# A change to a kernel

A Trainium2 kernel in raw Bass. Each change is traced through the code before it is run; then its result is given, and at the end why.

## The inputs

From the reference program:

~~~python
D_MODEL = 1024
BATCH = 1
SEQ = 256
DEPTH = 2
N_A = DEPTH // 2
N_B = DEPTH - N_A
D_FF = 2816
LRU_WIDTH = D_MODEL
LRU_BLOCKS = 4
LRU_BW = LRU_WIDTH // LRU_BLOCKS
CONV_W = 4
LRU_C = 8.0
N_HEADS = 16
HEAD_DIM = 64
D_ATTN = N_HEADS * HEAD_DIM
Q_BLOCK = 128
EPS = 1e-6
GRID_W = 64
CTX_LEN = 256
FOUR_GROUPS = 4
FOUR_GC = D_MODEL // 8
FOUR_WIDTH = FOUR_GROUPS * FOUR_GC
NA_HEADS = 8
NA_HEAD_DIM = D_MODEL // 16
NA_WIDTH = NA_HEADS * NA_HEAD_DIM
NA_WIN_ROWS = 8
NA_WIN_COLS = 16
POOL_SIZES = (2, 4, 8, 16)
POOL_GC = D_MODEL // len(POOL_SIZES)
MLP_HIDDEN = 4 * D_MODEL
N_MOD = 6
RMS_EPS = 1e-6
N_EVEN = (DEPTH + 1) // 2
N_ODD = DEPTH // 2
_drawn_inputs = setup_inputs
def setup_inputs(seed=0):
    out = dict(first_inputs(seed))
    for name, value in second_inputs(seed + 1).items():
        if name != "x":
            out[name + "_2"] = value
    return out
def setup_inputs(seed=0):
    import zlib
    import numpy as np
    out = dict(_drawn_inputs(seed))
    spreads = {}
    factors = {'ffn1_norm': 8.0,
     'mix_norm': 4.568,
     'a_b_r': 8.0,
     'a_b_i': 8.0,
     'kv_norm': 5.112,
     'k_norm': 8.0,
     'q_norm': 8.0,
     'ffn2_norm': 8.0,
     'norm1_g_2': 7.466,
     'norm2_g_2': 14.7,
     'q_norm_g_2': 24.853,
     'k_norm_g_2': 8.0,
     'rpb_2': 64.0,
     'pool_scale_2': 28.168}
    for name, (base, spread) in spreads.items():
        noise = np.random.default_rng([zlib.crc32(name.encode()), seed]).standard_normal(out[name].shape)
        drawn = base * np.exp(spread * noise) if base else spread * noise
        out[name] = __import__('jax').numpy.asarray(drawn.astype(out[name].dtype))
    for name, factor in factors.items():
        out[name] = (out[name] * factor).astype(out[name].dtype)
    return out
~~~

## The kernel

This version passes the check below. Parts that the changes do not touch are left out, as marked.

~~~python
from contextlib import ExitStack
import numpy as np
from concourse import bass, mybir
F32 = mybir.dt.float32
F32R = mybir.dt.float32r
ALU = mybir.AluOpType
ACT = mybir.ActivationFunctionType
AX_X = mybir.AxisListType.X
P = 128
D = 1024
T = 256
NC = D // P
FF = 2816
FFS = FF // P
MLP = 4096
MLS = MLP // P // 2
CONV = 4
HD = 64
EPS = 1e-6
NMOD = 6
BIG = -1e30
UNIT = 1024
RING = 8
AHEAD = 5
FFU = 4 * FFS + 2
MODG = 6
PHASES = [("ffn0", FFU), ("rec", 8), ("gate", 8), ("r", 2), ("i", 2), ("wout", 8), ("ffn1", FFU),
          ("k", 8), ("v", 8), ("ffn2", FFU), ("q", 8), ("wo", 8), ("ffn3", FFU),
          ("fq2", 8), ("k2", 4), ("v2", 4), ("four", 2), ("woe", 8), ("mlp0", 4 * MLS),
          ("pool", 2), ("mlp1", 4 * MLS)]
AT = {}
_n = 0
for _name, _count in PHASES:
    AT[_name] = _n
    _n += _count
UNITS = _n
assert UNITS % RING == 0
SMALL = ["ffn1_0", "ffn1_1", "mix_0", "mix_1", "kv", "ffn2_0", "ffn2_1", "n1_0", "n1_1", "n2_0", "n2_1",
         "cw0", "cw1", "cw2", "cw3", "cb", "br", "bi", "lam", "pscale"]
COL = {n: NC * i for i, n in enumerate(SMALL)}
# ... lines 41 to 44 left out
NSMALL = COL["kg"] + 4
CC = {"ident": 0, "ones": 128, "tri": 256, "headsum": 384, "stick": 512, "colmask": 896, "headbc": 960}
NCONST = CC["headbc"] + NC * P
NLATE = 1024 + 2 * P
STICK = T + P
TABW = 4 * 6 * HD
TY = {n: NC * i for i, n in enumerate(["cond", "cond2", "negabs", "e", "den", "q", "q2", "poly", "sp8", "nsp8", "relu",
                                       "G1", "Gc", "G2", "H1", "H2", "Gp", "na"])}
OPS = {n: i for i, n in enumerate("ffn0 mix0 y ffn1 kv ffn2 mix1 att ffn3 even mixed mlp0 pooled mlp1".split())}
ACC = {n: i for i, n in enumerate("ffn0 rec gate r i wout ffn1 k v ffn2 q wo ffn3 fq2 k2 v2 woe mlp0 pool mlp1".split())}
RD = {n: i for i, n in enumerate("ffn0 rec gate wout ffn1 k v ffn2 q wo ffn3 fq2 k2 v2 woe mlp0 pool mlp1".split())}
NORMS = "start ffn0 wout ffn1 ctx ffn2 wo ffn3 woe mlp0 pool".split()
NRM = {n: i for i, n in enumerate(NORMS)}
HN = {"k": 0, "q": 1, "q2": 2, "k2": 3}
HNP = {"k": 0, "q": 4, "q2": 8, "k2": 10}
HEAD_BANK = {"k": 0, "q": 4, "q2": 4, "k2": 5}
STEPS = {"ffn0": 0, "ffn1": FFS, "ffn2": 2 * FFS, "ffn3": 3 * FFS, "mlp0": 4 * FFS, "mlp1": 4 * FFS + MLS}
class Signals:
    def __init__(self, sem):
        self.params_in = sem("params_in")
        self.consts_in = sem("consts_in")
        self.x_in = sem("x_in")
        self.ctx_in = sem("ctx_in")
        self.late_in = sem("late_in")
# ... lines 69 to 155 left out
def build(nc, stream, x_in, ctx_in, small, consts, late, cnt, tab, out):
    with ExitStack() as es:
        def sb(name, cols, dt=F32):
            return es.enter_context(nc.sbuf_tensor(name, [P, cols], dt))
        raw = sb("raw", RING * UNIT)
        w_hi = sb("w_hi", RING * UNIT, F32R)
        w_lo = sb("w_lo", RING * UNIT, F32R)
        x_t = sb("x", NC * T)
        u_hi_t = sb("u_hi", NC * 2 * T, F32R)
        u_lo_t = sb("u_lo", NC * 2 * T, F32R)
# ... lines 166 to 176 left out
        psum = es.enter_context(nc.psum_tensor("psum", [P, 8, 512], F32))
        x = x_t[:, :].rearrange("p (k t) -> p k t", k=NC)
        u_hi = u_hi_t[:, :].rearrange("p (k t) -> p k t", k=NC)
        u_lo = u_lo_t[:, :].rearrange("p (k t) -> p k t", k=NC)
# ... lines 181 to 198 left out
        def ck(t, k=NC):
            return t[:, :].rearrange("p (k t) -> p k t", k=k)
        def col(name, k=0, n=1):
            return prm[:, COL[name] + k:COL[name] + k + n]
        def ty(name, k=0, n=1):
            return tiny[:, TY[name] + k:TY[name] + k + n]
        def half(b):
            return slice(b * 512, (b + 1) * 512)
        def bank2(b):
            return psum[:, b, :].rearrange("p (k t) -> p k t", k=2)
        def over2(row):
            return row.unsqueeze(1).broadcast_to([P, 2, T])
        def sem(name):
            return es.enter_context(nc.semaphore(name))
        S = Signals(sem)
        raw_landed = [sem(f"raw_landed{n}") for n in range(RING // 2)]
        tab_in = [sem(f"tab_in{n}") for n in range(2)]
        block = es.enter_context(nc.Block())
        @block.sync
        def _(sp):
            sp.dma_start(prm[:, :], small).then_inc(S.params_in, 16)
            sp.dma_start(x_t[:, :], x_in).then_inc(S.x_in, 16)
            def load(pair, src, i=0):
                slot = pair % (RING // 2)
                sp.dma_start(raw[:, 2 * slot * UNIT:2 * (slot + 1) * UNIT], src).then_inc(raw_landed[slot], 16)
            for pair in range(RING // 2):
                load(pair, stream[pair])
                if pair == 0:
                    sp.dma_start(cst[:, :], consts).then_inc(S.consts_in, 16)
            with sp.Fori(1, UNITS // RING) as i:
                for slot in range(RING // 2):
                    sp.wait_ge(S.lo_ready, RING * i + 2 * slot + 2 - RING)
                    load(slot, stream[i * (RING // 2) + slot])
            sp.wait_ge(S.out_done, 4 * 16)
        @block.gpsimd
        def _(pool):
            gp = nc.gpsimd
            def sum_squares(n):
                for b in range(1, 4):
                    pool.wait_ge(S.sq_ready, 4 * n + b + 1)
                    if b > 1:
                        pool.wait_ge(S.pool_sum, 3 * n + b - 1)
                    a = buf[4][:, half(0)]
                    gp.tensor_tensor(a, a, buf[4][:, half(b)], ALU.add).then_inc(S.pool_sum, 1)
                pool.wait_ge(S.pool_sum, 3 * n + 3)
                gp.tensor_tensor(buf[4][:, 0:T], buf[4][:, 0:T], buf[4][:, T:2 * T], ALU.add).then_inc(S.ssq_ready, 1)
            for n, name in enumerate(NORMS):
                if name == "ctx":
                    pool.dma_start(buf[3][:, :], ctx_in).then_inc(S.ctx_in, 16)
                if name == "woe":
                    pool.wait_ge(S.acc_ready, 4 * ACC["ffn3"] + 4)
                    pool.dma_start(buf5[:, 0:NLATE], late).then_inc(S.late_in, 16)
                    pool.wait_ge(S.v2_turned, 4)
                    pool.dma_start(buf[2][:, 0:TABW], tab[0]).then_inc(tab_in[0], 16)
                    pool.wait_ge(S.mixed_lo, 4)
                    pool.dma_start(buf[4][:, 0:TABW], tab[1]).then_inc(tab_in[1], 16)
                    pool.wait_ge(S.normed, HNP["k2"] + 4)
                    pool.dma_start(cst[:, CC["headbc"]:CC["headbc"] + 4 * T], cnt).then_inc(S.cnt_in, 16)
                sum_squares(n)
        @block.scalar
        def _(act):
            sc = nc.scalar
            nxt = [0]
            def split_hi(c, i=0):
                slot = c % RING
                act.wait_ge(raw_landed[slot // 2], 16 * (c // RING + 1 + i))
                if c >= RING or not isinstance(i, int):
                    act.wait_ge(S.unit_used, RING * i + c - RING + 2)
                u = slice(slot * UNIT, (slot + 1) * UNIT)
                sc.activation(w_hi[:, u], raw[:, u], ACT.Copy).then_inc(S.hi_ready, 1)
            def pump_to(last):
                while nxt[0] <= min(last, UNITS - 1):
                    split_hi(nxt[0])
                    nxt[0] += 1
            def x_updated(name, b):
                if name == "start":
                    act.wait_ge(S.x_in, 16)
                    act.wait_ge(S.params_in, 16)
                else:
                    act.wait_ge(S.acc_read, 4 * RD[name] + b + 1)
            def square(n, src, b):
                if b == 0 and n:
                    act.wait_ge(S.ms_psum, n)
                sc.activation(buf[4][:, half(b)], src[:, half(b)], ACT.Square).then_inc(S.sq_ready, 1)
            def root(n):
                act.wait_ge(S.ms_ready, n + 1)
                sc.activation(root_t[:, 0:T], ms[:, 0:T], ACT.Sqrt).then_inc(S.root_ready, 1)
            def gain_operand(gain, name, norm=True):
                for b in range(4):
                    x_updated(name, b)
                    for k in (2 * b, 2 * b + 1):
                        sc.activation(u_hi[:, k, 0:T], x[:, k, :], ACT.Identity, scale=col(gain, k))\
                          .then_inc(S.operand_hi, 1)
                    if norm:
                        square(NRM[name], x_t, b)
                if norm:
                    root(NRM[name])
            def norm_only(name):
                for b in range(4):
                    x_updated(name, b)
                    square(NRM[name], x_t, b)
                root(NRM[name])
            def buffer_operand(src, ready, base=0):
                for b in range(4):
                    act.wait_ge(ready, base + b + 1)
                    sc.activation(u_hi[:, 2 * b:2 * b + 2, 0:T], ck(src)[:, 2 * b:2 * b + 2, :], ACT.Copy)\
                      .then_inc(S.operand_hi, 2)
            def swiglu(name):
                c0, h0, g0 = AT[name], STEPS[name], MODG * int(name[3])
                assert nxt[0] == c0 + AHEAD
                def copy_rows(g):
                    act.wait_ge(S.mod_rows, g + 1)
                    if not isinstance(g, int) or g:
                        act.wait_ge(S.mod_turned, g)
                    sc.activation(mod_rows, psum[0:4, 6, :], ACT.Copy).then_inc(S.mod_copied, 1)
                def hidden(j, par, c, i=0, n_units=4):
                    act.wait_ge(S.up_scaled, h0 + j + 1)
                    sc.activation(sil, t2[:, 0:T], ACT.Silu).then_inc(S.gated, 1)
                    split_hi(c, i)
                    if n_units > 1:
                        split_hi(c + 1, i)
                    act.wait_ge(S.hid_f32, h0 + j + 1)
                    sc.activation(hid_hi[:, par, 0:T], h32[:, 0:T], ACT.Copy).then_inc(S.hid_hi_ready, 1)
                    for n in range(2, n_units):
                        split_hi(c + n, i)
                for n in range(5):
                    split_hi(c0 + n + AHEAD)
                with act.Fori(0, (FFS - 2) // 4) as i:
                    for s in range(4):
                        hidden(4 * i + s, s % 2, c0 + 5 + 4 * s + AHEAD, 2 * i)
                        if s == 1:
                            copy_rows(g0 + i)
                hidden(FFS - 2, 0, c0 + FFU - 5 + AHEAD)
                hidden(FFS - 1, 1, c0 + FFU - 1 + AHEAD, n_units=1)
                copy_rows(g0 + MODG - 1)
                nxt[0] = c0 + FFU + AHEAD
            def sqrelu(name):
                c0, h0 = AT[name], STEPS[name]
                assert nxt[0] == c0 + AHEAD
                def hidden(j, par):
                    act.wait_ge(S.hid_f32, h0 + j + 1)
                    sc.activation(hid_hi[:, par, :], h32, ACT.Copy).then_inc(S.hid_hi_ready, 1)
                pump_to(c0 + 1 + AHEAD)
                with act.Fori(0, (MLS - 2) // 2) as i:
                    for s in range(2):
                        c = c0 + 2 + 4 * s + AHEAD
                        split_hi(c, i)
                        split_hi(c + 1, i)
                        hidden(2 * i + s, s)
                        split_hi(c + 2, i)
                        split_hi(c + 3, i)
                nxt[0] = c0 + 4 * MLS - 6 + AHEAD
                pump_to(c0 + 4 * MLS - 5 + AHEAD)
                hidden(MLS - 2, 0)
                pump_to(c0 + 4 * MLS - 3 + AHEAD)
                hidden(MLS - 1, 1)
                pump_to(c0 + 4 * MLS - 1 + AHEAD)
            def head_norm(name, t, pieces, w):
                for b in range(pieces):
                    act.wait_ge(S.acc_read, 4 * RD["fq2" if name == "q2" else name] + b + 1 + (2 if name == "q2" else 0))
                    sc.activation(buf[4][:, half(b)], t[:, half(b)], ACT.Square).then_inc(S.head_sq, 1)
            def head_root(name, w):
                act.wait_ge(S.head_ms, HN[name] + 1)
                sc.activation(root_t[0:16, 0:w], ms[0:16, 0:w], ACT.Sqrt).then_inc(S.head_root, 1)
            act.wait_ge(S.params_in, 16)
            sc.activation(ty("cond", n=16), col("cond", n=16), ACT.Silu).then_inc(S.cond_silu, 1)
            act.wait_ge(S.cond_silu, 1)
            sc.activation(cond[:, :, 0:2], ty("cond", n=16).rearrange("p (k c) -> p k c", c=2), ACT.Copy).then_inc(S.cond_hi_ready, 1)
            act.wait_ge(S.lam_abs, 1)
            sc.activation(ty("e", n=NC), ty("negabs", n=NC), ACT.Exp).then_inc(S.lam_exp, 1)
            for b in range(4):
                x_updated("start", b)
                for k in (2 * b, 2 * b + 1):
                    sc.activation(u_hi[:, k, 0:T], x[:, k, :], ACT.Identity, scale=col("ffn1_0", k))\
                      .then_inc(S.operand_hi, 1)
                square(0, x_t, b)
                pump_to(b)
            root(0)
            pump_to(AHEAD - 1)
            swiglu("ffn0")
            gain_operand("mix_0", "ffn0")
            pump_to(AT["rec"] + 7 + 3)
            xc = ck(buf[0])
            for b in range(4):
                act.wait_ge(S.acc_read, 4 * RD["rec"] + b + 1)
                for k in (2 * b, 2 * b + 1):
                    sc.activation(xc[:, k, :], pad[:, k, 0:T], ACT.Identity, bias=col("cb", k), scale=col("cw0", k))\
                      .then_inc(S.conv_first, 1)
            pump_to(AT["gate"] + 7)
            for b in range(4):
                act.wait_ge(S.conv_tap, NC * (CONV - 2) + 2 * b + 2)
                sc.activation(u_hi[:, 2 * b:2 * b + 2, T:2 * T], xc[:, 2 * b:2 * b + 2, :], ACT.Copy)\
                  .then_inc(S.xc_hi, 1)
            pump_to(AT["i"] + 1)
# ... lines 393 to 423 left out
            act.wait_ge(S.acc_ready, 4 * ACC["v"] + 4)
            gain_operand("ffn1_1", "ffn1", norm=False)
            act.wait_ge(S.ctx_in, 16)
            act.wait_ge(S.head_sum, HN["k"] + 1)
# ... lines 428 to 444 left out
            def decay_terms(g):
                act.wait_ge(S.z_masked, g + 1)
                if g:
                    act.wait_ge(S.cum_ready, g)
                sc.activation(sp_t[:, 0:n_att], zs[g % 2][:, 0:n_att], ACT.Abs).then_inc(S.z_abs, 1)
                act.wait_ge(S.z_abs, g + 1)
                sc.activation(sp_t[:, 0:n_att], sp_t[:, 0:n_att], ACT.Exp, scale=-1.0).then_inc(S.e_ready, 1)
                act.wait_ge(S.e_ready, g + 1)
                sc.activation(sp_t[:, 0:n_att], sp_t[:, 0:n_att], ACT.Ln, bias=1.0).then_inc(S.l_ready, 1)
# ... lines 454 to 493 left out
            def na_exp(n):
                act.wait_ge(S.na_max, n + 1)
                e = buf5[:, (n % 2) * 512:(n % 2) * 512 + 512]
                sc.activation(e, e, ACT.Exp, bias=ty("na", 4 * (n % 2) + 1), accum_out=ty("na", 4 * (n % 2) + 2))\
                  .then_inc(S.na_e, 1)
            def na_turn(n):
                h, qt = n // 2, n % 2
                act.wait_ge(S.na_t, n + 1)
                if h >= 2:
                    act.wait_ge(S.na_o, h - 1)
                dst = pt[h % 2].rearrange("p (k q) -> p k q", k=4)[:, :, qt * P:(qt + 1) * P]
                sc.activation(dst, psum[:, 2 + qt, :].rearrange("p (k q) -> p k q", k=4), ACT.Copy)\
                  .then_inc(S.na_tout, 1)
            def na_hi(m):
                act.wait_ge(S.na_o, 2 * m + 2)
                sc.activation(u_hi[:, 4 + m, 0:T], psum[:, 4 + m % 2, 0:T], ACT.Copy).then_inc(S.operand_hi, 1)
# ... lines 510 to 531 left out
            for b in range(4):
                act.wait_ge(S.acc_read, 4 * RD["mlp1"] + b + 1)
                act.dma_start(out[:, half(b)], x_t[:, half(b)]).then_inc(S.out_done, 16)
        @block.vector
        def _(dve):
# ... lines 537 to 539 left out
            def link(ins):
                chain[0] += 1
                ins.then_inc(S.dve_chain, 1)
                dve.wait_ge(S.dve_chain, chain[0])
            def split_lo(c, i=0):
                dve.wait_ge(S.hi_ready, RING * i + c + 1)
                u = slice((c % RING) * UNIT, (c % RING + 1) * UNIT)
                ve.tensor_tensor(w_lo[:, u], raw[:, u], w_hi[:, u].bitcast(F32), ALU.subtract).then_inc(S.lo_ready, 1)
            def pump_to(last):
                while nxt[0] <= min(last, UNITS - 1):
                    split_lo(nxt[0])
                    nxt[0] += 1
            def acc_ready(name, b):
                dve.wait_ge(S.acc_ready, 4 * ACC[name] + b + 1)
            def inverse_root(m, r, y):
                link(ve.reciprocal(y, r))
                link(ve.scalar_tensor_tensor(r, y, -0.5, m, ALU.mult, ALU.mult))
                link(ve.tensor_tensor(r, r, y, ALU.mult))
                return ve.scalar_tensor_tensor(y, r, 1.5, y, ALU.add, ALU.mult)
            def rms(name):
                n = NRM[name]
                dve.wait_ge(S.ms_psum, n + 1)
                ve.tensor_scalar(ms[:, 0:T], psum[:, 7, 0:T], 1.0 / D, EPS, ALU.mult, ALU.add).then_inc(S.ms_ready, 1)
                dve.wait_ge(S.root_ready, n + 1)
                link(inverse_root(ms[:, 0:T], root_t[:, 0:T], rstd[:, :]))
            def update_x(name, coef=None):
                for b in range(4):
                    acc_ready(name, b)
                    if coef is None or isinstance(coef, float):
                        ins = ve.scalar_tensor_tensor(x_t[:, half(b)], psum[:, b, :], coef or 1.0, x_t[:, half(b)],
                                                      ALU.mult, ALU.add)
                    else:
                        for k in (2 * b, 2 * b + 1):
                            ins = ve.scalar_tensor_tensor(x[:, k, :], bank2(b)[:, k % 2, :], coef(k), x[:, k, :],
                                                          ALU.mult, ALU.add)
                    ins.then_inc(S.acc_read, 1)
            def gain_operand_lo(op, gain, first=0):
                for k in range(first, NC):
                    dve.wait_ge(S.operand_hi, NC * OPS[op] + k + 1)
                    ve.scalar_tensor_tensor(u_lo[:, k, 0:T], x[:, k, :], col(gain, k), u_hif[:, k, 0:T],
                                            ALU.mult, ALU.subtract).then_inc(S.operand_ready, 1)
            def update_and_operand(name, op, gain, coef):
                for b in range(5):
                    if b < 4:
                        acc_ready(name, b)
                        ve.scalar_tensor_tensor(x_t[:, half(b)], psum[:, b, :], coef, x_t[:, half(b)],
                                                ALU.mult, ALU.add).then_inc(S.acc_read, 1)
                    if b:
# ... lines 588 to 591 left out
            def buffer_operand_lo(op, src):
                for b in range(4):
                    dve.wait_ge(S.operand_hi, NC * OPS[op] + 2 * b + 2)
                    ve.tensor_tensor(u_lo[:, 2 * b:2 * b + 2, 0:T], ck(src)[:, 2 * b:2 * b + 2, :],
                                     u_hif[:, 2 * b:2 * b + 2, 0:T], ALU.subtract).then_inc(S.operand_ready, 2)
            def full_norm(src, dst, gain, shift, done):
                for b in range(4):
                    link(ve.tensor_tensor(ck(dst)[:, 2 * b:2 * b + 2, :], src[:, 2 * b:2 * b + 2, :],
                                          over2(rstd[:, :]), ALU.mult))
                    for k in (2 * b, 2 * b + 1):
                        ins = ve.tensor_scalar(ck(dst)[:, k, :], ck(dst)[:, k, :], gain(k), shift(k),
                                               ALU.mult, ALU.add)
                    ins.then_inc(done, 1)
            def swiglu(name):
                c0, h0, g0 = AT[name], STEPS[name], MODG * int(name[3])
                l, j0 = int(name[3]) // 2, 4 * MODG * (int(name[3]) % 2)
                assert nxt[0] == c0 + AHEAD, (name, nxt[0], c0)
                def hidden(j, par, c, i=0, n_units=4):
                    dve.wait_ge(S.up_ready, h0 + j + 1)
                    ve.tensor_tensor(t2.rearrange("p (k t) -> p k t", k=2), bank2(4 + par), over2(rstd[:, :]),
                                     ALU.mult).then_inc(S.up_scaled, 1)
                    split_lo(c, i)
                    dve.wait_ge(S.gated, h0 + j + 1)
                    ve.tensor_tensor(h32[:, 0:T], sil, t2[:, T:2 * T], ALU.mult).then_inc(S.hid_f32, 1)
                    if n_units > 1:
                        split_lo(c + 1, i)
                    dve.wait_ge(S.hid_hi_ready, h0 + j + 1)
                    ve.tensor_tensor(hid_lo[:, par, 0:T], h32[:, 0:T], hid_hif[:, par, 0:T], ALU.subtract)\
                      .then_inc(S.hid_ready, 1)
                    for n in range(2, n_units):
                        split_lo(c + n, i)
                for n in range(5):
                    split_lo(c0 + n + AHEAD)
                with dve.Fori(0, (FFS - 2) // 4) as i:
                    for s in range(4):
                        hidden(4 * i + s, s % 2, c0 + 5 + 4 * s + AHEAD, 2 * i)
                        if s == 2:
                            modulation(l, j0 + 4 * i, g0 + i)
                hidden(FFS - 2, 0, c0 + FFU - 5 + AHEAD)
                hidden(FFS - 1, 1, c0 + FFU - 1 + AHEAD, n_units=1)
                modulation(l, j0 + 4 * MODG - 4, g0 + MODG - 1)
                nxt[0] = c0 + FFU + AHEAD
            def modulation(l, j, g):
                dve.wait_ge(S.mod_turned, g + 1)
                where = bass.ds(j, 4) if not isinstance(j, int) else slice(j, j + 4)
                ve.tensor_reduce(mod[:, l, where, :], psum[:, 7, 0:16].rearrange("p (m t c) -> p m c t", m=4, t=2),
                                 AX_X, ALU.add).then_inc(S.mod_read, 1)
            def modulation_bias(l):
                dve.wait_ge(S.mod_read, 2 * MODG * (l + 1))
                bias = prm[:, COL["bmod"] + 48 * l:COL["bmod"] + 48 * (l + 1)].unsqueeze(2).broadcast_to([P, 48, 2])
                link(ve.tensor_tensor(mod[:, l, :, :], mod[:, l, :, :], bias, ALU.add))
            def part(l, n, k=None, c=0):
                if k is None:
                    return mod[:, l, NC * n:NC * (n + 1), c]
                return mod[:, l, NC * n + k, c:c + 1]
            def scale_gain(dst, l, n, gain, c=0):
                link(ve.scalar_tensor_tensor(ty(dst, n=NC), part(l, n, c=c), 1.0, col(gain, n=NC), ALU.add, ALU.mult))
            def sqrelu(name):
                c0, h0 = AT[name], STEPS[name]
                assert nxt[0] == c0 + AHEAD
                def hidden(j, par, c, i=0):
                    dve.wait_ge(S.up_ready, h0 + j + 1)
                    ve.tensor_scalar(t2, psum[:, 4 + par, :], 0.0, None, ALU.max).then_inc(S.up_scaled, 1)
                    dve.wait_ge(S.up_scaled, h0 + j + 1)
                    ve.tensor_tensor(h32, t2, t2, ALU.mult).then_inc(S.hid_f32, 1)
                    split(c, i)
                    split(c + 1, i)
                    dve.wait_ge(S.hid_hi_ready, h0 + j + 1)
                    ve.tensor_tensor(hid_lo[:, par, :], h32, hid_hif[:, par, :], ALU.subtract).then_inc(S.hid_ready, 1)
                    split(c + 2, i)
                    split(c + 3, i)
                last = min(c0 + 4 * MLS + AHEAD, UNITS)
                def split(c, i):
                    if not isinstance(i, int) or c < last:
                        split_lo(c, i)
                pump_to(c0 + 1 + AHEAD)
                with dve.Fori(0, (MLS - 2) // 2) as i:
                    for s in range(2):
                        hidden(2 * i + s, s, c0 + 2 + 4 * s + AHEAD, i)
                hidden(MLS - 2, 0, c0 + 4 * MLS - 6 + AHEAD)
                hidden(MLS - 1, 1, c0 + 4 * MLS - 2 + AHEAD)
                nxt[0] = last
            def head_norm(name, t, chunks, w, gain, b0):
                n = HN[name]
                dve.wait_ge(S.head_sum, n + 1)
                ve.tensor_scalar(ms[0:16, 0:w], psum[0:16, HEAD_BANK[name], 0:w], 1.0 / HD, EPS, ALU.mult, ALU.add)\
                  .then_inc(S.head_ms, 1)
                dve.wait_ge(S.head_root, n + 1)
                inverse_root(ms[0:16, 0:w], root_t[0:16, 0:w], head_rs[0:16, 0:w]).then_inc(S.head_rs, 1)
                for b in range(chunks * w // 512):
                    dve.wait_ge(S.head_bc, HNP[name] + b + 1)
                    ve.scalar_tensor_tensor(t[:, half(b)], t[:, half(b)], col(gain), psum[:, b0 + b, :],
                                            ALU.mult, ALU.mult).then_inc(S.normed, 1)
            dve.wait_ge(S.cond_hi_ready, 1)
            ve.tensor_tensor(cond[:, :, 2:4], ty("cond", n=16).rearrange("p (k c) -> p k c", c=2), condf[:, :, 0:2],
                             ALU.subtract)\
              .then_inc(S.cond_ready, 1)
            link(ve.tensor_scalar(ty("relu", n=NC), col("lam", n=NC), -1.0, 0.0, ALU.mult, ALU.max))
            link(ve.tensor_scalar(ty("q", n=NC), col("lam", n=NC), 0.0, None, ALU.max))
            link(ve.tensor_tensor(ty("negabs", n=NC), ty("relu", n=NC), ty("q", n=NC), ALU.add))
            ve.tensor_scalar(ty("negabs", n=NC), ty("negabs", n=NC), -1.0, None, ALU.mult).then_inc(S.lam_abs, 1)
            pump_to(0)
            gain_operand_lo("ffn0", "ffn1_0")
            pump_to(3)
            rms("start")
            pump_to(AHEAD - 1)
            dve.wait_ge(S.lam_exp, 1)
            e, den, q, q2, poly = (ty(n, n=NC) for n in ("e", "den", "q", "q2", "poly"))
            link(ve.tensor_scalar(den, e, 2.0, None, ALU.add))
            link(ve.reciprocal(den, den))
            link(ve.tensor_tensor(q, e, den, ALU.mult))
            link(ve.tensor_tensor(q2, q, q, ALU.mult))
            link(ve.tensor_scalar(poly, q2, 1.0 / 15, None, ALU.mult))
            for m in (13, 11, 9, 7, 5, 3):
                link(ve.scalar_tensor_tensor(poly, poly, 1.0 / m, q2, ALU.add, ALU.mult))
            link(ve.scalar_tensor_tensor(poly, poly, 1.0, q, ALU.add, ALU.mult))
            link(ve.scalar_tensor_tensor(poly, poly, 2.0, ty("relu", n=NC), ALU.mult, ALU.add))
            ve.tensor_scalar(ty("sp8", n=NC), poly, 8.0, None, ALU.mult).then_inc(S.lam_ready, 1)
            ve.tensor_scalar(ty("nsp8", n=NC), poly, -8.0, None, ALU.mult).then_inc(S.lam_ready, 1)
            swiglu("ffn0")
            update_and_operand("ffn0", "mix0", "mix_0", 0.5)
# ... lines 713 to 721 left out
            for tap in range(1, CONV):
                for k in range(NC):
                    if tap == 1:
                        dve.wait_ge(S.conv_first, k + 1)
                    else:
                        dve.wait_ge(S.conv_tap, NC * (tap - 2) + k + 1)
                    ve.scalar_tensor_tensor(xc[:, k, :], pad[:, k, tap:tap + T], col(f"cw{tap}", k), xc[:, k, :],
# ... lines 729 to 814 left out
            def heads4(t):
                return t[:, 0:n_att].rearrange("p (h c) -> p h c", h=4)
            def mask_scores(g):
                dve.wait_ge(S.z_ready, g + 1)
                if g >= 2:
                    dve.wait_ge(S.o_ready, g - 1)
                if g == 0:
                    dve.wait_ge(S.consts_in, 16)
                ve.scalar_tensor_tensor(heads4(zs[g % 2]), psum[:, 0:4, 0:STICK], HD ** -0.5,
                                        stick.unsqueeze(1).broadcast_to([P, 4, STICK]), ALU.mult, ALU.add)\
                  .then_inc(S.z_masked, 1)
            def softplus(g):
                dve.wait_ge(S.l_ready, g + 1)
                ve.scalar_tensor_tensor(sp_t[:, 0:n_att], zs[g % 2][:, 0:n_att], 0.0, sp_t[:, 0:n_att],
                                        ALU.max, ALU.add).then_inc(S.sp_ready, 1)
# ... lines 830 to 892 left out
            def na_scores(n):
# ... lines 894 to 907 left out
                link(ve.tensor_reduce(ty("na", a), s, AX_X, ALU.max))
                ve.tensor_scalar(ty("na", a + 1), ty("na", a), -1.0, None, ALU.mult).then_inc(S.na_max, 1)
            def na_normalise(n):
                s = buf5[:, (n % 2) * 512:(n % 2) * 512 + 512]
                a = 4 * (n % 2)
                dve.wait_ge(S.na_e, n + 1)
                link(ve.reciprocal(ty("na", a + 3), ty("na", a + 2)))
                ve.tensor_scalar(s, s, ty("na", a + 3), None, ALU.mult).then_inc(S.na_p, 1)
            def na_lo(m):
                dve.wait_ge(S.operand_hi, NC * OPS["mixed"] + 4 + m + 1)
                ve.tensor_tensor(u_lo[:, 4 + m, 0:T], psum[:, 4 + m % 2, 0:T], u_hif[:, 4 + m, 0:T],
                                 ALU.subtract).then_inc(S.operand_ready, 1)
# ... lines 920 to 935 left out
            W = T + 16
            def pieces(g):
                return [buf[g][:, n * 2 * W:(n + 1) * 2 * W].rearrange("p (k t) -> p k t", k=2) for n in range(3)]
# ... lines 939 to 977 left out
        def _(pe):
            te = nc.tensor
            def unit_ready(c, i=0):
                pe.wait_ge(S.lo_ready, RING * i + c + 1)
            def operand(name, k):
                pe.wait_ge(S.operand_ready, NC * OPS[name] + k + 1)
            def read(name, b):
                pe.wait_ge(S.acc_read, 4 * RD[name] + b + 1)
            def norm_sum(name):
                n = NRM[name]
                pe.wait_ge(S.ssq_ready, n + 1)
                if n == 0:
                    pe.wait_ge(S.consts_in, 16)
                te.matmul(psum[:, 7, 0:T], ones, buf[4][:, 0:T], start=True, stop=True).then_inc(S.ms_psum, 1)
            def product(dst, c, at, hi, lo, first, last):
                w = slice((c % RING) * UNIT + at, (c % RING) * UNIT + at + P)
                ins = te.matmul(dst, w_hi[:, w], hi, start=first, stop=False, skip_group_check=True)
                if begun[0] != c:
                    ins.then_inc(S.unit_used, 1)
                    begun[0] = c
                te.matmul(dst, w_hi[:, w], lo, start=False, stop=False, skip_group_check=True)
                return te.matmul(dst, w_lo[:, w], hi, start=False, stop=last, skip_group_check=True)
            begun = [-1]
            def all_k(c, i, dst, op=None):
                unit_ready(c, i)
                for k in range(NC):
                    if op:
                        operand(op, k)
                    ins = product(dst, c, k * P, u_hi[:, k, 0:T], u_lo[:, k, 0:T], k == 0, k == NC - 1)
                return ins
            def one_k(c, i, hi, lo, b0, first, last, free=None):
                unit_ready(c, i)
                for n in range(NC):
                    if free and n % 2 == 0:
                        free(n // 2)
                    ins = product(bank2(b0 + n // 2)[:, n % 2, :], c, n * P, hi, lo, first and n % 2 == 0, last)
                    if last and n % 2:
                        ins.then_inc(S.acc_ready, 1)
            def project(name, op, b0, free=None, hooks={}):
                for k in range(NC):
                    operand(op, k)
                    one_k(AT[name] + k, 0, u_hi[:, k, 0:T], u_lo[:, k, 0:T], b0, k == 0, k == NC - 1,
                          free if k == 0 else None)
                    if k in hooks:
                        hooks[k]()
            def block_diagonal(name, b0, t0, ready):
                for n in range(4):
# ... lines 1025 to 1033 left out
                    ins.then_inc(S.acc_ready, 1)
            def modulate(c, i, q, g):
                unit_ready(c, i)
                if q == 0 and not (isinstance(g, int) and g == 0):
                    pe.wait_ge(S.mod_copied, g)
                if q == 0 and not isinstance(g, int):
                    pe.wait_ge(S.mod_read, g - 1)
                for kk in range(2):
                    at = slice((c % RING) * UNIT + kk * 512, (c % RING) * UNIT + (kk + 1) * 512)
                    k = 2 * q + kk
                    ins = te.matmul(psum[0:4, 6, :], cond[:, k, :], w_hi[:, at], start=k == 0, stop=False,
                                    skip_group_check=True)
                    if kk == 0:
                        ins.then_inc(S.unit_used, 1)
                    ins = te.matmul(psum[0:4, 6, :], cond[:, k, :], w_lo[:, at], start=False, stop=k == NC - 1,
                                    skip_group_check=True)
                if q == 3:
                    ins.then_inc(S.mod_rows, 1)
            def turn_modulation():
                for m in range(4):
                    ins = te.transpose(psum[:, 7, 4 * m:4 * m + 4], mod_rows[:, m * P:(m + 1) * P], ident[0:4, 0:4])
                ins.then_inc(S.mod_turned, 1)
            def up(c, i, j, par, h0, op=None):
                if not isinstance(j, int) or j >= 2:
                    pe.wait_ge(S.up_scaled, h0 + j - 1)
                all_k(c, i, bank2(4 + par)[:, 0, :], op)
                all_k(c + 1, i, bank2(4 + par)[:, 1, :]).then_inc(S.up_ready, 1)
            def swiglu(name, norm):
                c0, h0, g0 = AT[name], STEPS[name], MODG * int(name[3])
                def down(j, par, c, i=0, first=False, last=False):
                    pe.wait_ge(S.hid_ready, h0 + j + 1)
                    one_k(c, i, hid_hi[:, par, 0:T], hid_lo[:, par, 0:T], 0, first, last)
                if g0 == 0:
                    pe.wait_ge(S.cond_ready, 1)
                for q in range(2):
                    modulate(c0 + q, 0, q, g0)
                up(c0 + 2, 0, 0, 0, h0, name)
                norm_sum(norm)
                modulate(c0 + 4, 0, 2, g0)
                up(c0 + 5, 0, 1, 1, h0)
                modulate(c0 + 7, 0, 3, g0)
                pe.wait_ge(S.ms_ready, NRM[norm] + 1)
                down(0, 0, c0 + 8, first=True)
                with pe.Fori(0, (FFS - 2) // 4) as i:
                    for s in range(4):
                        j, c = 2 + 4 * i + s, c0 + 9 + 4 * s
                        up(c, 2 * i, j, s % 2, h0)
                        modulate(c + 2, 2 * i, s, g0 + i + 1)
                        if s == 0:
                            turn_modulation()
                        down(j - 1, 1 - s % 2, c + 3, 2 * i)
                pe.wait_ge(S.mod_copied, g0 + MODG)
                pe.wait_ge(S.mod_read, g0 + MODG - 1)
                turn_modulation()
                down(FFS - 1, 1, c0 + FFU - 1, last=True)
            def sqrelu(name):
                c0, h0 = AT[name], STEPS[name]
                def down(j, par, c, i=0, first=False, last=False):
                    pe.wait_ge(S.hid_ready, h0 + j + 1)
                    for n in range(2):
                        one_k(c + n, i, hid_hi[:, par, n * T:(n + 1) * T], hid_lo[:, par, n * T:(n + 1) * T], 0,
                              first and n == 0, last and n == 1)
                up(c0, 0, 0, 0, h0, name)
                up(c0 + 2, 0, 1, 1, h0)
                down(0, 0, c0 + 4, first=True)
                with pe.Fori(0, (MLS - 2) // 2) as i:
                    for s in range(2):
                        j, c = 2 + 2 * i + s, c0 + 6 + 4 * s
                        up(c, i, j, s, h0)
                        down(j - 1, 1 - s, c + 2, i)
                down(MLS - 1, 1, c0 + 4 * MLS - 2, last=True)
            def head_sums(name, sq, chunks, w, free):
                b = HEAD_BANK[name]
                free()
                for m in range(chunks):
                    pe.wait_ge(S.head_sq, HNP[name] + (m * w) // 512 + 1)
                    ins = te.matmul(psum[0:16, b, 0:w], headsum[:, m, :], sq[:, m * w:(m + 1) * w],
                                    start=m == 0, stop=m == chunks - 1)
                ins.then_inc(S.head_sum, 1)
            def head_spread(name, chunks, w, b0, free=lambda b: None):
                pe.wait_ge(S.head_rs, HN[name] + 1)
                per = 512 // w
                for m in range(chunks):
                    b = b0 + m // per
                    if m % per == 0:
                        free(m // per)
                    ins = te.matmul(psum[:, b, (m % per) * w:(m % per + 1) * w], headbc[:, m, :], head_rs[0:16, 0:w],
                                    start=m % per == 0, stop=True, skip_group_check=True)
                    if m % per == per - 1:
                        ins.then_inc(S.head_bc, 1)
# ... lines 1124 to 1127 left out
            def xc_ready(n):
                pe.wait_ge(S.xc_lo, n + 1)
            def r_free(n):
                xc_ready(n)
                read("rec", n)
            def i_free(n):
                xc_ready(n)
                read("gate", n)
# ... lines 1136 to 1140 left out
            def kv_norm():
                pe.wait_ge(S.mod_read, 2 * MODG)
                norm_sum("ffn1")
            def k_sums():
                head_sums("k", buf[4], NC, T, lambda: read("k", 0))
            def k_spread():
                head_spread("k", NC, T, 0, lambda b: read("k", b))
# ... lines 1148 to 1246 left out
            def token_dft(g):
# ... lines 1248 to 1250 left out
                if g < 2:
                    pe.wait_ge(S.head_ms, HN["q2"] + 1 + g)
                else:
                    pe.wait_ge(S.dft1_out, g - 1)
                for qt in range(2):
# ... lines 1256 to 1260 left out
            for g in range(4):
# ... lines 1262 to 1265 left out
                if g:
                    pe.wait_ge(S.mixed_lo, g)
                te.matmul(psum[:, 6, 0:T], dftc[:, 0:P], ab[:, 0:T], start=True, stop=False)
                te.matmul(psum[:, 6, 0:T], dftc[:, P:2 * P], ab[:, T:2 * T], start=False, stop=True)\
                  .then_inc(S.dft2, 1)
                pe.wait_ge(S.mixed_lo, g + 1)
# ... lines 1272 to 1274 left out
                unit_ready(c)
                product(psum[:, 7, 0:T], c, (g % 2) * P, hid_hi[:, g % 2, 0:T], hid_lo[:, g % 2, 0:T], True, True)\
                  .then_inc(S.dft3, 1)
            q2, k2 = ck(buf[0])[:, 4:8, :], ck(buf[1], 4)
            vt = ck(buf[3], 4)
            pt = [buf[0][:, 0:1024], buf5[:, 1024:2048]]
            def na_scores(n):
                h, qt = n // 2, n % 2
                m, p0 = h // 2, HD * (h % 2)
                if n == 0:
                    pe.wait_ge(S.normed, HNP["k2"] + 4)
                if n >= 2:
                    pe.wait_ge(S.na_s, n - 1)
                te.matmul(psum[:, n % 2, :], q2[p0:p0 + HD, m, qt * P:(qt + 1) * P], k2[p0:p0 + HD, m, :],
                          start=True, stop=True).then_inc(S.na_z, 1)
            def na_turn(n):
                qt = n % 2
                p = buf5[:, (n % 2) * 512:(n % 2) * 512 + 512]
                pe.wait_ge(S.na_p, n + 1)
                if n >= 2:
                    pe.wait_ge(S.na_tout, n - 1)
                for kt in range(4):
                    ins = te.transpose(psum[:, 2 + qt, kt * P:(kt + 1) * P], p[:, kt * P:(kt + 1) * P], ident)
                ins.then_inc(S.na_t, 1)
# ... lines 1299 to 1323 left out
def weight_stream(w):
    units = np.zeros((UNITS, P, UNIT), np.float32)
    def k_in(m):
        return m.reshape(-1, P, D)
    def n_out(m):
        return m.reshape(NC, P, -1, P).transpose(2, 1, 0, 3).reshape(-1, P, D)
    def blocks(m):
        return m.reshape(2, 2, 2, P, 2, P).transpose(0, 3, 1, 2, 4, 5).reshape(2, P, UNIT)
    def halves(m):
        return m.reshape(4, 2, P, 512).transpose(0, 2, 1, 3).reshape(4, P, UNIT)
    mods = w["w_mod_2"].reshape(2, 4, 2, P, 12, 512).transpose(0, 4, 1, 3, 2, 5).reshape(-1, P, UNIT)
    for f, (w13, w2) in enumerate([("ffn1_w13", "ffn1_w2"), ("ffn2_w13", "ffn2_w2")] * 2):
        l, c0 = f // 2, AT[f"ffn{f}"]
        u13, u2 = n_out(w[w13][l]), k_in(w[w2][l])
        m0 = 4 * MODG * f
        units[c0:c0 + 2] = mods[m0:m0 + 2]
        for j in range(FFS):
            c = c0 + 2 + 4 * j - (j > 0)
            units[c], units[c + 1], units[c + 2] = u13[j], u13[FFS + j], mods[m0 + 2 + j]
            if j:
                units[c + 3] = u2[j - 1]
        units[c0 + FFU - 1] = u2[FFS - 1]
    for m, name in enumerate(["mlp0", "mlp1"]):
        c0 = AT[name]
        u1, u2 = n_out(w["w_mlp1_2"][m]), k_in(w["w_mlp2_2"][m])
        for j in range(MLS):
            c = c0 + 4 * j - 2 * (j > 0)
            units[c:c + 2] = u1[2 * j:2 * j + 2]
            if j:
                units[c + 2:c + 4] = u2[2 * j - 2:2 * j]
        units[c0 + 4 * MLS - 2:c0 + 4 * MLS] = u2[2 * MLS - 2:]
    a_in, w_even, w_kv = w["a_w_in"][0], w["w_in_even_2"][0], w["w_kv"]
    whole = {"gate": a_in[:, :D], "rec": a_in[:, D:], "wout": w["a_w_out"][0], "k": w_kv[:, :D], "v": w_kv[:, D:],
             "q": w["b_w_q"][0], "wo": w["b_w_o"][0], "fq2": w_even[:, :D], "woe": w["w_out_even_2"][0]}
    for name, m in whole.items():
        units[AT[name]:AT[name] + 8] = k_in(m)
    for name, m in {"r": w["a_w_r"][0], "i": w["a_w_i"][0], "pool": w["w_pool_2"][0]}.items():
        units[AT[name]:AT[name] + 2] = blocks(m)
    units[AT["k2"]:AT["k2"] + 4] = halves(w_even[:, D:D + 512])
    units[AT["v2"]:AT["v2"] + 4] = halves(w_even[:, D + 512:])
    four = w["w_four_2"][0].transpose(1, 0, 2).reshape(P, 4 * P)
    units[AT["four"], :, :2 * P], units[AT["four"] + 1, :, :2 * P] = four[:, :2 * P], four[:, 2 * P:]
    return units.reshape(UNITS // 2, 2, P, UNIT).transpose(0, 2, 1, 3).reshape(UNITS // 2, P, 2 * UNIT)
def by_feature(v):
    return v.reshape(NC, P).T
# ... lines 1369 to 1384 left out
def shape_constants():
# ... lines 1386 to 1388 left out
    cst[:, CC["ones"]:CC["ones"] + P] = 1.0
    cst[:, CC["tri"]:CC["tri"] + P] = p[:, None] >= p[None, :]
    for m in range(NC):
        for half in range(2):
            h = 2 * m + half
            cst[HD * half:HD * (half + 1), CC["headsum"] + 16 * m + h] = 1.0
            cst[h, CC["headbc"] + P * m + HD * half:CC["headbc"] + P * m + HD * (half + 1)] = 1.0
    diagonal = np.where(p[:, None] < p[None, :], 0.0, BIG)
    cst[:, CC["stick"]:CC["stick"] + P] = diagonal
    cst[:, CC["stick"] + T:CC["stick"] + STICK] = diagonal
    c = np.arange(64)
    start = np.clip(c - 8, 0, 48)
    window = (c[None, :] >= start[:, None]) & (c[None, :] < start[:, None] + 16)
    cst[:, CC["colmask"]:CC["colmask"] + HD] = np.tile(np.where(window, 0.0, BIG), (2, 1))
    late = np.zeros((P, NLATE), np.float32)
# ... lines 1404 to 1414 left out
def bias_windows(rpb):
    wide = np.zeros((8, 15, 3 * 64), np.float32)
    wide[:, :, 64:64 + 31] = rpb
    tab = np.zeros((2, P, 4, 6, 64), np.float32)
    for c in range(64):
        at = 64 + 15 - c
        rows = wide[:, :, at:at + 64]
        tab[:, c] = rows[:, 5:11].reshape(2, 4, 6, 64)
        tab[:, 64 + c] = rows[:, 4:10].reshape(2, 4, 6, 64)
    return tab.reshape(2, P, TABW)
def kernel(**inputs):
# ... lines 1426 to 1428 left out
    def tokens(v):
        return np.ascontiguousarray(v.reshape(T, NC, P).transpose(2, 1, 0).reshape(P, NC * T))
    cst, late, cnt = shape_constants()
    arrays = {"stream": weight_stream(w), "x_in": tokens(w["x"][0]), "ctx_in": tokens(w["ctx_2"][0]),
              "small": small_params(w), "consts": cst, "late": late, "cnt": cnt, "tab": bias_windows(w["rpb_2"][0])}
    nc = bacc.Bacc("TRN2", target_bir_lowering=False, num_devices=1)
    args = {}
    for name, a in arrays.items():
        arrays[name] = np.ascontiguousarray(a)
        args[name] = nc.dram_tensor(name, a.shape, mybir.dt.from_np(a.dtype), kind="ExternalInput").ap()
    out = nc.dram_tensor("out", (P, NC * T), F32, kind="ExternalOutput").ap()
# ... lines 1440 to 1443 left out
~~~

## The check

Each version is built for the chip and then run in the instruction-level simulator with its race detector on. The run must end, and the outputs must be finite and agree with the reference within bounds. A version can fail by a data race, a semaphore race, a deadlock, NaN or inf, wrong values, a read of memory that it has not written, or a refusal by the build. The simulator fills memory that was never written with NaN and refuses most reads of bytes that still belong to an earlier tile.

## Change 1, to the kernel above

~~~diff
--- before.py
+++ after.py
@@ -21,7 +21,7 @@
 BIG = -1e30
 UNIT = 1024
 RING = 8
-AHEAD = 5
+AHEAD = 6
 FFU = 4 * FFS + 2
 MODG = 6
 PHASES = [("ffn0", FFU), ("rec", 8), ("gate", 8), ("r", 2), ("i", 2), ("wout", 8), ("ffn1", FFU),
@@ -217,13 +217,14 @@
         @block.sync
         def _(sp):
             sp.dma_start(prm[:, :], small).then_inc(S.params_in, 16)
-            sp.dma_start(x_t[:, :], x_in).then_inc(S.x_in, 16)
             def load(pair, src, i=0):
                 slot = pair % (RING // 2)
                 sp.dma_start(raw[:, 2 * slot * UNIT:2 * (slot + 1) * UNIT], src).then_inc(raw_landed[slot], 16)
             for pair in range(RING // 2):
                 load(pair, stream[pair])
                 if pair == 0:
+                    sp.dma_start(x_t[:, :], x_in).then_inc(S.x_in, 16)
+                if pair == 2:
                     sp.dma_start(cst[:, :], consts).then_inc(S.consts_in, 16)
             with sp.Fori(1, UNITS // RING) as i:
                 for slot in range(RING // 2):
@@ -1065,13 +1066,11 @@
                     one_k(c, i, hid_hi[:, par, 0:T], hid_lo[:, par, 0:T], 0, first, last)
                 if g0 == 0:
                     pe.wait_ge(S.cond_ready, 1)
-                for q in range(2):
+                for q in range(4):
                     modulate(c0 + q, 0, q, g0)
-                up(c0 + 2, 0, 0, 0, h0, name)
+                up(c0 + 4, 0, 0, 0, h0, name)
                 norm_sum(norm)
-                modulate(c0 + 4, 0, 2, g0)
-                up(c0 + 5, 0, 1, 1, h0)
-                modulate(c0 + 7, 0, 3, g0)
+                up(c0 + 6, 0, 1, 1, h0)
                 pe.wait_ge(S.ms_ready, NRM[norm] + 1)
                 down(0, 0, c0 + 8, first=True)
                 with pe.Fori(0, (FFS - 2) // 4) as i:
@@ -1336,12 +1335,14 @@
         l, c0 = f // 2, AT[f"ffn{f}"]
         u13, u2 = n_out(w[w13][l]), k_in(w[w2][l])
         m0 = 4 * MODG * f
-        units[c0:c0 + 2] = mods[m0:m0 + 2]
+        units[c0:c0 + 4] = mods[m0:m0 + 4]
         for j in range(FFS):
-            c = c0 + 2 + 4 * j - (j > 0)
-            units[c], units[c + 1], units[c + 2] = u13[j], u13[FFS + j], mods[m0 + 2 + j]
+            c = c0 + 4 + 2 * j if j < 2 else c0 + 4 * j + 1
+            units[c], units[c + 1] = u13[j], u13[FFS + j]
+            if j > 1:
+                units[c + 2] = mods[m0 + 2 + j]
             if j:
-                units[c + 3] = u2[j - 1]
+                units[c + (2 if j == 1 else 3)] = u2[j - 1]
         units[c0 + FFU - 1] = u2[FFS - 1]
     for m, name in enumerate(["mlp0", "mlp1"]):
         c0 = AT[name]
~~~

### Trace

1. The hunks, in order.
 - `AHEAD = 5` becomes 6. This shifts every split index on ACT and DVE in `swiglu` and `sqrelu`, the asserts on `nxt[0]`, and both `pump_to(AHEAD - 1)` calls. It touches ring slots of `raw`, `w_hi`, `w_lo` and the waits on `raw_landed`, `unit_used`, `hi_ready`.
 - In sync: the `x_in` load moves behind `load(0)`, and the `consts` load moves behind `load(2)`. Semaphores `x_in` and `consts_in` are touched.
 - In PE `swiglu`: the four opening `modulate` calls take units c0..c0+3, `up` 0 takes c0+4 and c0+5, `norm_sum` follows, and `up` 1 takes c0+6 and c0+7. Banks 4, 5, 6, 7 are touched.
 - In `weight_stream`: the unit placement for the first steps of each ffn changes.

2. Does the stream agree with the PE order? For j=0, c = c0+4, holding u13[0] and u13[22]. For j=1, c = c0+6, and `units[c + 2]` = c0+8 takes u2[0]. For j=2, c = c0+9: c0+9 and c0+10 are up, c0+11 is `mods[m0 + 4]`, c0+12 is u2[1]. The PE loop at i=0, s=0 uses up at c0+9, modulate at c0+11, down at c0+12. A middle trip, i=2, s=1, gives j=11 and c = c0+9+4+32 = c0+45, and the stream gives 4*11+1 = 45. The last, j=21, gives c0+85..c0+88, with c0+89 for u2[21], which is FFU-1. The mods used are 4 + 20 = 24 = 4*MODG. The layout agrees.

3. Do the moved loads break an order? ACT waits `S.x_in` and `S.params_in` in `x_updated("start", b)`. PE waits `consts_in` in `norm_sum` for n == 0, before `ones` is read. Each load has its own semaphore, and the sync queue waits on nothing before its Fori loop. The first four pair loads, x, and the constants are therefore all issued. The move only changes when they land.

4. Do the new split ranges tile the units? With AHEAD = 6, the opening five splits are c0+6..c0+10. The Fori starts at c0+11, and its last trip (i=4, index shift 2*i*8 = 64) ends at c0+5+12+6+3+64 = c0+90. The tail covers c0+91..c0+94, then c0+95, and `nxt[0]` becomes c0+96 = c0+FFU+6. For mlp1 the Fori's last ACT split is c0+2+4+6+3+48 = c0+63, which is UNITS-1 as MLS is 16. No index runs past the stream.

5. Is a slot overwritten too soon? ACT `split_hi(c)` waits `unit_used` at c-RING+2 = c-6, so unit c-7 has completed its first matmul. MATMULs start and complete in program order, as the Trainium skill's TensorE page states, so every matmul of unit c-8 has finished and its w_hi slot is free. DVE's `split_lo(c)` follows `hi_ready` c+1, so w_lo inherits that order. The farther lead makes no overwrite; any cost appears as waiting.

6. The waits at the start of ffn0, with real numbers (c0 = 0). DVE's printed order is: `pump_to(0)`, `gain_operand_lo("ffn0", "ffn1_0")`, `pump_to(3)`, `rms("start")`, `pump_to(AHEAD - 1)`. Before `rms("start")`, DVE has split units 0..3, so `lo_ready` is 4. `rms` then executes `dve.wait_ge(S.ms_psum, n + 1)` with n = 0 and needs `ms_psum` 1.
 The only printed increment of `ms_psum` is the matmul in `norm_sum`. In the new `swiglu` it follows `up(c0 + 4, 0, 0, 0, h0, name)`. That call runs `all_k` on unit 4 and then unit 5, and `unit_ready(4)` is `pe.wait_ge(S.lo_ready, 5)`.

7. Can anything else raise `lo_ready` to 5? It is incremented only by `split_lo`, on DVE, and the split of unit 4 sits in `pump_to(AHEAD - 1)`, after `rms`. ACT does not help: its start loop ends with `pump_to(3)`, then `root(0)` waits `S.ms_ready` 1, which DVE issues inside `rms` after `ms_psum`. So PE waits for `lo_ready` 5 at value 4, DVE waits for `ms_psum` 1 at 0, and ACT waits for `ms_ready` 1 at 0. The three close a cycle.
 The old order needed only units 0..3 before `norm_sum`: two modulates and the two units of the first up. The PE call for ffn0 lies in omitted lines, but `start` is the first norm, and the printed `swiglu` puts its `norm_sum` after unit 5.

8. Would the steady loop run if it were reached? ACT `hidden(1)` has c = c0+5+4+6 = c0+15 and splits c0+15..c0+18. `split_hi(c0 + 18)` waits `unit_used` at c0+12, so unit c0+11 must have begun. On PE, unit c0+11 is `modulate(c + 2, 2 * i, s, g0 + i + 1)` at i=0, s=0, which first waits `mod_copied` at g0+1. That count comes from `copy_rows(g0 + i)`, which ACT issues at `s == 1` only after `hidden` returns. ACT waits for PE to begin c0+11, and PE waits for ACT's copy. With AHEAD = 5 the last split there was c0+17, needing only c0+10. This is a second independent cycle, later than the first.

9. Does `sqrelu` at the new lead have the same fault? ACT's split c0+9 before `hidden(0)` needs unit c0+2 begun, which is the second up and does not depend on `hidden`. Split c0+11 needs c0+4, the first down, which waits `hid_ready` h0+1; DVE issues that before its own split of c0+10. For step 1, split c0+13 needs c0+6, whose `up_scaled` wait is met by step 0. This section drains.

10. Are the shifted PSUM uses in `swiglu` still ordered? Bank 6 receives all four modulates with `start=k == 0` on the first only, and `copy_rows` follows `mod_rows`. Bank 7 gets `norm_sum` after `up` 0, and its reader waits `ms_psum`. No new pair of unordered accesses appears.

11. Weighing. The data layout, load moves and slot reuse hold. The first fault met is the start-up cycle of steps 6 and 7: it depends on no timing, since the three engines wait in fixed program order. The cycle of step 8 would stop the run soon after, on every schedule too. Neither lets an output be written, so wrong values are not reached first. The forecast is a deadlock.

Verdict before the run: it deadlocks (chance of passing: 2 in 100).

### Result

The version deadlocked.

~~~text
DeadlockException: Deadlock detected!
simulate(): machine quiescent with 16 timeline(s) still parked — deadlock:
  core 0 I-120: parked on SemWait { wait: SyncWait { sync_type: semaphore, id: 114, ant_name: Some("sq_ready"), wait_mode: sem_ge_imm, wait_value: Some(6), wait_reg: None }, receive_overhead_ns: 35 }
  core 0 I-1944: parked on SemWait { wait: SyncWait { sync_type: semaphore, id: 117, ant_name: Some("ms_psum"), wait_mode: sem_ge_imm, wait_value: Some(1), wait_reg: None }, receive_overhead_ns: 7 }
  core 0 I-265: parked on SemWait { wait: SyncWait { sync_type: semaphore, id: 118, ant_name: Some("ms_ready"), wait_mode: sem_ge_imm, wait_value: Some(1), wait_reg: None }, receive_overhead_ns: 8 }
[cut]
~~~

## Trying a fix

Steps 6 and 7 found it: I-1944 waits on `ms_psum` 1, I-265 on `ms_ready` 1. Pool's I-120 is a bystander; the message is cut. Step 8's cycle follows. Step 9 misses mlp0's tail: DVE splits c0+69 before the `hid_ready` that unit c0+62 needs.

~~~diff
--- before.py
+++ after.py
@@ -328,5 +328,5 @@
                     for s in range(4):
                         hidden(4 * i + s, s % 2, c0 + 5 + 4 * s + AHEAD, 2 * i)
-                        if s == 1:
+                        if s == 0:
                             copy_rows(g0 + i)
                 hidden(FFS - 2, 0, c0 + FFU - 5 + AHEAD)
@@ -657,7 +657,7 @@
                     ve.tensor_tensor(h32, t2, t2, ALU.mult).then_inc(S.hid_f32, 1)
                     split(c, i)
-                    split(c + 1, i)
                     dve.wait_ge(S.hid_hi_ready, h0 + j + 1)
                     ve.tensor_tensor(hid_lo[:, par, :], h32, hid_hif[:, par, :], ALU.subtract).then_inc(S.hid_ready, 1)
+                    split(c + 1, i)
                     split(c + 2, i)
                     split(c + 3, i)
@@ -1069,6 +1069,7 @@
                 for q in range(4):
                     modulate(c0 + q, 0, q, g0)
+                operand(name, NC - 1)
+                norm_sum(norm)
                 up(c0 + 4, 0, 0, 0, h0, name)
-                norm_sum(norm)
                 up(c0 + 6, 0, 1, 1, h0)
                 pe.wait_ge(S.ms_ready, NRM[norm] + 1)
~~~

`norm_sum` again needs only four split units and the full operand, as before the change. At `s == 0`, `copy_rows` needs unit c0+7, which the preceding split of c0+14 already required, so unit c0+11 can begin. In mlp0's tail `hid_ready` now precedes the blocked split. The main risk is in left-out pumps that use `AHEAD`: one unit more of lead may wait on a later operand there, most likely around pool and mlp1. Chance of passing: 66 in 100.

The patched version passed the check.

The passing run confirms the three hunks together, none of them alone; the patched version was not run on a chip. The patch cures the fault. It orders more than the fault needs: `up` 0 now waits for the whole operand and the sum of squares. Splitting units 4 and 5 before `rms` and `root(0)` would mend the start of ffn0 instead. The forecast's "`copy_rows` needs unit c0+7" is false for the first trip: `mod_rows` comes with c0+3. Its main risk guessed at left-out pumps.

## Why change 1 failed

The rule is in the code: each engine meets its waits in program order, so a producer may not wait on a signal that its consumer raises only after a unit that the producer splits later. The old order put `norm_sum` right after unit 3, and that protected these lines. A chip would hang too; the Trainium skill's page Debugging Trainium Hangs lists unsatisfiable semaphore waits as a cause of hangs (not run).

The trace in hindsight. Steps 6 and 7 decided it. PE's call for ffn0 rested on left-out lines.

Step 9 is false: "This section drains." For mlp0's last step, DVE splits c0+68 and c0+69 before `hid_lo`. ACT's split of c0+69 needs `unit_used` c0+63, so unit c0+62 begun; that is `down(MLS - 1, ...)`, waiting for `hid_ready` h0+16, which DVE issues after that split. This third cycle was not run alone; the patched version removes it by moving `split(c + 1, i)` behind `hid_lo`. In mlp1 those splits are skipped.

Step 8's second cycle is right by recount (not run alone): the patched version moves `copy_rows` to `s == 0`, ahead of the split of c0+18.

To carry over. When a prefetch lead or the order of streamed units changes, list for each consumer the highest unit it needs before each signal, and check that every producer splits that unit before it waits on that signal, in the opening, the steady loop and the last step of each phase. Check the other direction too, as in the second and third cycles: a split that waits for an earlier unit to begin must come after every signal from the same engine that the consumer needs to begin that unit.
